# A change to a kernel

A Trainium2 kernel in raw Bass. Each change is traced through the code before it is run; then its result is given, and at the end why.

## The inputs

From the reference program:

~~~python
D_MODEL = 2048
BATCH = 1
SEQ = 256
DEPTH = 1
N_META = 16
CONV_CH = D_MODEL
CONV_WIDTH = 31
GLA_HEADS = 4
GLA_DK = D_MODEL // 2 // GLA_HEADS
GLA_DV = D_MODEL // GLA_HEADS
GLA_GATE_RANK = 16
GLA_TAU = 16.0
GLA_CHUNK = 64
PEER_HEADS = 8
PEER_NKEYS = 128
PEER_N = PEER_NKEYS * PEER_NKEYS
PEER_DK = 256
PEER_TOPK = 16
PEER_TOKEN_BLOCK = 128
EPS = 1e-6
COL_CONV = 2 * CONV_CH
COL_Q = GLA_HEADS * GLA_DK
COL_K = GLA_HEADS * GLA_DK
COL_V = GLA_HEADS * GLA_DV
COL_R = GLA_HEADS * GLA_DV
COL_A = GLA_GATE_RANK
COL_MERGE = 2 * D_MODEL
COL_TOTAL = COL_CONV + COL_Q + COL_K + COL_V + COL_R + COL_A + COL_MERGE
N_MEM = 256
N_MIXERS = 2
EXPAND = 2
INNER = EXPAND * D_MODEL
XA_HEADS = 4
XA_WIDTH = INNER // 4
XA_DIM = XA_WIDTH // XA_HEADS
MIX_WIDTH = INNER - XA_WIDTH
DN_HEAD_DIM = 128
DN_V_HEADS = MIX_WIDTH // DN_HEAD_DIM
DN_QK_HEADS = DN_V_HEADS // 2
DN_QK_WIDTH = DN_QK_HEADS * DN_HEAD_DIM
DN_CONV = 4
DN_CHUNK = 64
SB_HEAD_DIM = 128
SB_BLOCK = 128
def setup_inputs(seed=0):
    out = dict(first_inputs(seed))
    for name, value in second_inputs(seed + 1).items():
        if name != "x":
            out[name + "_2"] = value
    return out
def setup_inputs(seed=0):
    import zlib
    import numpy as np
    out = dict(_drawn_inputs(seed))
    spreads = {}
    factors = {'conv_ln_g': 2.966,
     'conv_ln_b': 3.087,
     'gla_norm_g': 3.449,
     'norm_g_2': 3.802,
     'mem_norm_g_2': 8.0,
     'xa_q_norm_g_2': 8.0,
     'xa_k_norm_g_2': 8.0,
     'dn_out_norm_g_2': 6.136}
    for name, (base, spread) in spreads.items():
        noise = np.random.default_rng([zlib.crc32(name.encode()), seed]).standard_normal(out[name].shape)
        drawn = base * np.exp(spread * noise) if base else spread * noise
        out[name] = __import__('jax').numpy.asarray(drawn.astype(out[name].dtype))
    for name, factor in factors.items():
        out[name] = (out[name] * factor).astype(out[name].dtype)
    return out
~~~

## The kernel

This version passes the check below. Parts that the changes do not touch are left out, as marked.

~~~python
import itertools
import math
from contextlib import ExitStack, contextmanager
import concourse.bass as bass
from concourse import mybir
F32 = mybir.dt.float32
U32 = mybir.dt.uint32
ALU = mybir.AluOpType
ACT = mybir.ActivationFunctionType
AX = mybir.AxisListType
ds = bass.ds
P = 128
D = 2048
# ... lines 14 to 17 left out
MT = TX // P
# ... lines 19 to 37 left out
GSUB = 16
PH, NKEY, PTOP = 8, 128, 16
CD = 1280
DH = 128
# ... lines 42 to 63 left out
def build(nc, a, out):
# ... lines 65 to 84 left out
    with outer:
# ... lines 86 to 91 left out
        iota = tensor("iota", [P, NKEY])
# ... lines 93 to 98 left out
        mem = tensor("mem", [P, MEM])
# ... lines 100 to 108 left out
        def load_panels(sp, source, turns, g0, first=1):
# ... lines 110 to 126 left out
        NT, NSUB = 2 * GH, GC // GSUB
        FS = 5
        first = [x for j in range(KT) for x in (("a", j), ("b", j))]
# ... lines 130 to 142 left out
        rT, bT, S = spot(16896, KT, TX), spot(20992, NT, T), spot(23168, NT, GDV)
# ... lines 144 to 169 left out
        with phase() as c:
# ... lines 171 to 183 left out
            with nc.Block() as block:
# ... lines 185 to 427 left out
                def _(act):
                    at = [2 * KT]
                    def evict_to(upto):
                        for n in range(at[0], upto):
# ... lines 432 to 435 left out
                            if kind in "kq":
                                nc.scalar.activation(kq[:, t if kind == "k" else NT + t, :], src[:, 0:T], ACT.Copy).then_inc(kq_out, 1)
                            elif kind == "v":
                                nc.scalar.activation(vm[:, t, :], src[:, 0:NM], ACT.Copy).then_inc(v_out, 1)
                                nc.scalar.activation(vT[:, t, :], src[:, NM:T], ACT.Copy).then_inc(v_out, 1)
# ... lines 441 to 454 left out
                    def fade(x, src, by):
                        nc.scalar.activation(x, src, ACT.Exp, scale=1.0 / GTAU).then_inc(by, 1)
                    def kt_evict(n, L):
                        act.wait_ge(kt_done, n + 1)
                        nc.scalar.activation(kdt[0:L, :, :], PS[0:L, 0:2, :].rearrange("p b (t n) -> p (b t) n", n=P),
                                             ACT.Copy).then_inc(kt_out, 1)
                    def vt_evict(n, L):
                        act.wait_ge(vt_done, n + 1)
                        nc.scalar.activation(vt[0:L, :, :], PS[0:L, 0:4, :], ACT.Copy).then_inc(vt_out, 1)
                    def o_norm(n):
# ... lines 465 to 470 left out
                        nc.scalar.activation(rsn[:, 0, :], ssn, ACT.Sqrt, bias=eps_c[:, :], scale=1.0 / GDV).then_inc(o_roots, 1)
                    def o_evict(n):
                        act.wait_ge(o_inv, n + 1)
                        for h in range(GH):
                            nc.scalar.activation(o_tok[:, h, :], PS[:, h, :], ACT.Copy, scale=rsn[:, 1, h:h + 1]).then_inc(o_out, 1)
# ... lines 476 to 482 left out
                    for m, rows in enumerate((P, P, NM)):
                        nc.scalar.activation(ss[0:rows, 1, m:m + 1], ss[0:rows, 0, m:m + 1], ACT.Sqrt,
                                             bias=eps_c[0:rows, :], scale=1.0 / D).then_inc(rt_done, 1)
                    act.wait_ge(par_in, 16)
                    for k in range(1, KT, 2):
                        act.wait_ge(tr, k + 1)
                        nc.scalar.activation(xT[:, k, :], PS[:, norm_bank(k), 0:T], ACT.Copy,
                                             scale=pcol("norm1_g", k)).then_inc(ev_act, 1)
# ... lines 491 to 496 left out
                    nc.scalar.activation(alT, PS[0:GRANK, 0, 0:T], ACT.Copy).then_inc(al_out, 1)
                    for half in range(2):
                        evict_to(34 + 2 * half)
                        tb, col, _ = PAR["b_alpha"]
                        for t in range(4 * half, 4 * half + 4):
                            act.wait_ge(z_ready, t + 1)
                            nc.scalar.activation(bT[:, t, :], PS[:, t % 4, 0:T], ACT.Identity,
                                                 bias=par[:, tb, col + t:col + t + 1]).then_inc(z_out, 1)
                    act.wait_ge(z_out, NT)
                    nc.scalar.activation(ls, bT, ACT.Abs).then_inc(lg, 1)
                    act.wait_ge(lg, 1)
                    nc.scalar.activation(ls, ls, ACT.Exp, scale=-1.0).then_inc(lg, 1)
                    act.wait_ge(lg, 2)
                    nc.scalar.activation(ls, ls, ACT.Ln, bias=1.0).then_inc(lg, 1)
# ... lines 511 to 524 left out
                    nc.scalar.activation(rstd, PS[:, 1, 0:TX], ACT.Sqrt, bias=eps_c[:, :], scale=1.0 / D).then_inc(root, 1)
                    evict_to(54)
                    act.wait_ge(normed, 1)
                    for k in range(KT):
                        nc.scalar.activation(conv_y[:, k, :], conv_y[:, k, :], ACT.Silu, bias=pcol("conv_ln_b", k),
                                             scale=pcol("conv_ln_g", k)).then_inc(conv_act, 1)
# ... lines 531 to 557 left out
                def _(dve):
# ... lines 559 to 582 left out
                    def chunk_diffs(n):
# ... lines 584 to 589 left out
                        for sub in range(NSUB):
# ... lines 591 to 596 left out
                            ins = nc.vector.tensor_tensor(qs[:, :, sub * GSUB:w], b[:, :, sub * GSUB:w],
                                                          r.broadcast_to([P, NT, GSUB]), ALU.subtract)
                        ins.then_inc(diffs, 1)
                    def ks_mul(n, half):
                        k0 = NM + n * GC
                        for sub in range(NSUB):
                            w = (sub + 1) * GSUB
                            x = ks(half, sub)
                            ins = nc.vector.tensor_tensor(x, x, kq[:, NT // 2 * half:NT // 2 * (half + 1), k0:k0 + w], ALU.mult)
                        ins.then_inc(muls, 1)
# ... lines 607 to 626 left out
                    def state(n, half):
                        dve.wait_ge(s_done, 2 * n + half + 1)
                        for t in range(4 * half, 4 * half + 4):
                            if n == 0:
                                ins = nc.vector.tensor_copy(S[:, t, :], PS[:, t % 4, :])
                            else:
                                ins = nc.vector.scalar_tensor_tensor(S[:, t, :], S[:, t, :], dec[:, t, :], PS[:, t % 4, :],
                                                                     ALU.mult, ALU.add)
                        ins.then_inc(s_out, 1)
# ... lines 636 to 644 left out
                    nc.vector.tensor_tensor_reduce(out=S[:, 0:4, :].rearrange("p t n -> p (t n)"), in0=xtok[:, 1, :], in1=xtok[:, 1, :],
                                                   scale=1.0, scalar=0.0, op0=ALU.mult, op1=ALU.add,
# ... lines 647 to 665 left out
                    done = 0
                    tb, col, _ = PAR["conv_b"]
                    for g in range(KT // 2):
                        dve.wait_ge(glu, 2 * g + 2)
                        for tap in range(CONV_W):
                            for j in (2 * g, 2 * g + 1):
                                src = hp[:, j % 4, tap:tap + TX]
                                w = cw[:, tap * KT + j:tap * KT + j + 1]
                                if tap == 0:
                                    ins = nc.vector.tensor_scalar(acc[:, j % 4, :], src, w, par[:, tb, col + j:col + j + 1],
                                                                  ALU.mult, ALU.add)
                                else:
                                    dve.wait_ge(taps_done, done - 1)
                                    dst = acc[:, j % 4, :] if tap < CONV_W - 1 else conv_y[:, j, :]
                                    ins = nc.vector.scalar_tensor_tensor(dst, src, w, acc[:, j % 4, :], ALU.mult, ALU.add)
                                ins.then_inc(taps_done, 1)
# ... lines 682 to 699 left out
                    nc.vector.tensor_tensor(conv_y, conv_y, mu.unsqueeze(1).broadcast_to([P, KT, TX]), ALU.subtract).then_inc(centred, 1)
# ... lines 701 to 712 left out
                    nc.vector.tensor_tensor(conv_y, conv_y, rstd.unsqueeze(1).broadcast_to([P, KT, TX]), ALU.mult).then_inc(normed, 1)
# ... lines 714 to 739 left out
        HN, US, GS, VS, OS = MT * PH, 4, 4, 4, 4
# ... lines 741 to 745 left out
        W1 = spot(4096, NKEY, P)
        weights_of = (W0, W1)
        Ug = spot(12544, US, D)
        mem_tok, kraw, grow = spot(16640, MT, D), spot(20736, 2 * PH, P), spot(33536, D)
        keyT, memT = spot(31488, 2 * PH, P), spot(27392, KT, TX)
        scores = (spot(33536, PH, 2 * NKEY), spot(25344, PH, 2 * NKEY))
        q2T = spot(22272, 2, 2, TX)
        first, second = spot(22272, OS, NKEY), spot(22272 + OS * NKEY, OS, NKEY)
        Vg = spot(23296, GS, CG)
        Vd = spot(23296 + GS * CG, VS, CD)
        assert 23296 + GS * CG + VS * CD <= 31488
# ... lines 757 to 763 left out
        keys, wall, turned = piece(MT, 2, P), piece(MT, P), piece(3, P)
        ex, den, rden = piece(HN, PTOP), piece(HN), piece(HN)
        dots, gel, negmax = piece(2, PTOP), piece(PTOP), piece(HN)
        assert _o[0] <= 22272
        _o[0] = 23296
        sw2, cand, cand2 = piece(2, NKEY), piece(PTOP * PTOP), piece(PTOP * PTOP)
        val, idxf, posf, best = piece(2, PTOP), piece(2, PTOP), piece(2, PTOP), piece(HN, PTOP)
        hot, ssp, ssm = piece(2, PTOP, PTOP), piece(MT, 8), piece(2, MT)
        rs2, ssf = piece(2, MT), piece(6, MT)
        assert _o[0] <= 25344
        LOWEST = -3.0e38
        LINKS = 20
        WS = 5
        wts = ring[:, :, :, :].rearrange("p s k n -> p (s k n)")[:, 0:WS * KT * P].rearrange("p (s k n) -> p s k n", k=KT, n=P)
        wt_in = [sem(f"wt_in{s}") for s in range(WS)]
        ab_in = sem("wab_in")
# ... lines 780 to 797 stand in the diff
            vg_in = [sem(f"vg_in{s}") for s in range(GS)]
            vd_in = [sem(f"vd_in{s}") for s in range(VS)]
            with nc.Block() as block:
                @block.sync
                def _(sp):
                    for m in range(MT):
                        sp.dma_start(mem_tok[:, m, :], a["mem_2"][0, m * P:(m + 1) * P, :]).then_inc(m_in, 16)
                    load_panels(sp, wout_panel, 2, G_WO)
                    load_panels(sp, wq_panel, 2, G_WQ, 0)
                    load_turn(sp, kvk_panel, 0, G_KK)
                    load_turn(sp, kvv_panel, 0, G_KV)
                    sp.wait_ge(found, HN)
                    sp.wait_ge(tile_ready, KV_END)
                    for i in range(NKEY):
                        if i >= VS:
                            sp.wait_ge(vd_used, i - VS + 1)
                        sp.dma_start(Vd[:, i % VS, :], a["peer_vd"][i * P:(i + 1) * P, :]).then_inc(vd_in[i % VS], 16)
                        if i == 80:
                            sp.wait_ge(vd_used, 32)
                            sp.dma_start(frow, a["normf_g"].unsqueeze(0).broadcast_to([P, D])).then_inc(f_in, 16)
                            sp.dma_start(wab, a["dn_ab"]).then_inc(ab_in, 16)
                    for s in range(WS):
                        sp.wait_ge(vd_used, min(16 * (s + 1), NKEY - 1))
                        sp.dma_start(wts[:, s, :, :], a["dn_tiles"][48 + s]).then_inc(wt_in[s], 16)
                @block.gpsimd
                def _(pool):
                    for m in range(MT):
                        nc.gpsimd.dma_start(h_tok[:, m, :], a["x"][0, m * P:(m + 1) * P, :]).then_inc(x_in, 16)
                    for n, name in enumerate(("peer_k1", "peer_k2")):
                        nc.gpsimd.dma_start(kraw[:, n * PH:(n + 1) * PH, :],
                                            a[name][0].rearrange("h n d -> n h d")).then_inc(k_in, 16)
                    nc.gpsimd.dma_start(grow, a["norm2_g"][0:1, :].broadcast_to([P, D])).then_inc(g_in, 16)
                    for n in range(HN):
                        pool.wait_ge(found, n + 1)
                        for j in range(PTOP):
                            at = n * PTOP + j
                            if at >= US:
                                pool.wait_ge(u_used, at - US + 1)
                                pool.sem_inc(pool_step, 1)
                            nc.gpsimd.indirect_dma_start(
                                Ug[:, at % US, :], None, a["peer_u"][0],
                                bass.IndirectOffsetOnAxis(ap=idx[:, n, j:j + 1], axis=0)).then_inc(u_in[at % US], 16)
                    pool.wait_ge(exp_ready, HN)
# ... lines 841 to 846 stand in the diff
                            nc.gpsimd.indirect_dma_start(
                                Vg[:, at % GS, :], None, a["peer_vg"],
                                bass.IndirectOffsetOnAxis(ap=idx[:, n, j:j + 1], axis=0)).then_inc(vg_in[at % GS], 16)
                    pool.wait_ge(x_in, 32)
                    pool.wait_ge(k_in, 32)
                    pool.wait_ge(g_in, 16)
                @block.tensor
                def _(pe):
                    def h_transposes(p):
                        pe.wait_ge(h_added, 2 * p + 2)
                        if p == 0:
                            pe.wait_ge(kt_out, 1)
                        elif p >= 2:
# ... lines 860 to 865 left out
                    def mem_transposes(n):
# ... lines 867 to 869 left out
                        elif n >= 2:
# ... lines 871 to 876 left out
                    for p in range(2 * RING):
# ... lines 878 to 887 left out
                        if p == 0:
                            pe.wait_ge(k_in, 32)
                            for n in range(2 * PH):
# ... lines 891 to 898 left out
                    def score_products(h):
# ... lines 900 to 903 left out
                        elif h >= 2:
                            pe.wait_ge(sc_out, 2 * h - 2)
                        for m in range(MT):
                            for side in range(2):
# ... lines 908 to 911 left out
                    for h in range(PH):
                        s = h % RING
                        pe.wait_ge(slot_loaded[s], 16 * (G_WQ // RING + 1 + h // RING))
                        for side in range(2):
# ... lines 916 to 920 left out
                            for k in range(KT):
# ... lines 922 to 926 left out
                                last = nc.tensor.matmul(PS[:, n % 4, 0:TX], ring[:, s, k, side * P:(side + 1) * P], xnT[:, k, :],
                                                        start=(k == 0), stop=(k == KT - 1))
                            last.then_inc(tile_ready, 1)
                            if h and side == 0:
                                score_products(h - 1)
                    score_products(PH - 1)
                    pe.wait_ge(mt_out, KT)
                    for s in range(RING):
                        pe.wait_ge(slot_loaded[s], 16 * (G_KK // RING + 1))
                        for h in range(TPP):
                            t = s * TPP + h
                            if t < 4:
                                pe.wait_ge(q_out, 2 * PH - 3 + t)
                            else:
                                pe.wait_ge(kk_taken, t - 3)
# ... lines 942 to 945 left out
                    for s in range(RING):
                        pe.wait_ge(slot_loaded[s], 16 * (G_KV // RING + 1))
                        for m in range(MT):
                            t = s * MT + m
                            if t < 4:
                                pe.wait_ge(kk_taken, TPI - 3 + t)
                            else:
                                pe.wait_ge(kv_taken, t - 3)
# ... lines 954 to 957 left out
                    def pick_transposes(m):
                        pe.wait_ge(found, PH * (m + 1))
                        if m == 0:
                            pe.wait_ge(sc_out, 2 * PH)
                        else:
                            pe.wait_ge(it_out, m)
                        for side in range(2):
                            nc.tensor.transpose(PS[:, 5, side * P:(side + 1) * P], keys[:, m, side, :], ident[:, :])
                        pe.wait_ge(w_ready, PH * (m + 1))
                        nc.tensor.transpose(PS[:, 5, 2 * P:3 * P], wall[:, m, :], ident[:, :]).then_inc(it_done, 1)
                    def dense(i, m):
                        pe.wait_ge(vd_in[i % VS], 16 * (i // VS + 1))
                        if i == 0:
                            pe.wait_ge(w_out, NKEY // 4 * (m + 1))
                            if m == 0:
                                pe.wait_ge(kv_taken, TPI)
                                pe.wait_ge(sc_out, 2 * PH)
                        for at in range(0, CD, BANK):
                            w = min(BANK, CD - at)
                            to = PS[:, 2 * m + at // BANK, :] if w == BANK else PS[:, 4 + m, 0:w]
                            last = nc.tensor.matmul(to, weights_of[m][:, i, :], Vd[:, i % VS, at:at + w],
                                                    start=(i == 0), stop=(i == NKEY - 1))
                        return last
                    for m in range(MT):
                        pick_transposes(m)
                        for t in range(P):
# ... lines 984 to 990 stand in the diff
                            if m and t % 32 == 31:
                                dense(t // 32, 0)
                    for i in range(NKEY):
                        if i >= VS:
                            dense(i, 0)
                        last = dense(i, 1)
                        if i < NKEY - 1:
                            last.then_inc(vd_used, 1)
                        else:
                            last.then_inc(y_dense, 1)
# ... lines 1001 to 1010 left out
                def _(act):
                    def h_evict(p):
                        act.wait_ge(ht_done, p + 1)
                        for k in range(2):
                            nc.scalar.activation(xnT[:, 2 * p + k, :], PS[:, 4 + p % 2, k * TX:(k + 1) * TX], ACT.Copy,
                                                 scale=pcol("norm2_g", 2 * p + k)).then_inc(ht_out, 1)
# ... lines 1017 to 1021 left out
                    def mem_evict(n):
                        act.wait_ge(mt_done, n + 1)
                        for k in range(2):
                            nc.scalar.activation(memT[:, 2 * n + k, :], PS[:, 6 + n % 2, k * TX:(k + 1) * TX], ACT.Copy,
                                                 scale=pcol("mem_norm_g_2", 2 * n + k)).then_inc(mt_out, 1)
                    for p in range(2 * RING):
                        if p == 1:
                            act.wait_ge(kt_tr, 1)
                            nc.scalar.activation(keyT, PS[:, 4:8, :].rearrange("p b (t n) -> p (b t) n", n=P), ACT.Copy).then_inc(kt_out, 1)
# ... lines 1031 to 1035 left out
                            nc.scalar.activation(ssm[:, 1, :], ssm[:, 0, :], ACT.Sqrt, bias=eps_c[:, :], scale=1.0 / D).then_inc(m_roots, 1)
                        if p == 2:
                            act.wait_ge(m_scale, 1)
                            for m in range(MT):
                                nc.scalar.activation(mem_tok[:, m, :], mem_tok[:, m, :], ACT.Copy,
                                                     scale=ssm[:, 0, m:m + 1]).then_inc(m_scaled, 1)
# ... lines 1042 to 1051 left out
                    nc.scalar.activation(rs2[:, 1, :], rs2[:, 0, :], ACT.Sqrt, bias=eps_c[:, :], scale=1.0 / D).then_inc(h_roots, 1)
                    def score_evict(h):
# ... lines 1054 to 1057 left out
                        for m in range(MT):
                            nc.scalar.activation(scores[m][:, h, :], PS[:, 4 + h % 2, m * 2 * NKEY:(m + 1) * 2 * NKEY], ACT.Copy,
                                                 scale=rs2[:, 0, m:m + 1]).then_inc(sc_out, 1)
                    def gates(n):
                        act.wait_ge(max_ready, n + 1)
                        nc.scalar.activation(ex[:, n, :], best[:, n, :], ACT.Exp, bias=negmax[:, n:n + 1],
                                             accum_out=den[:, n:n + 1]).then_inc(exp_ready, 1)
                    def gelu(n):
                        act.wait_ge(u_used, PTOP * (n + 1))
                        if n:
                            act.wait_ge(w_ready, n)
                        nc.scalar.activation(gel, dots[:, n % 2, :], ACT.Gelu).then_inc(gelu_ready, 1)
                    def w_evict(g):
                        m, t = divmod(4 * g, P)
                        act.wait_ge(oh_used, 4 * g + 4)
                        nc.scalar.activation(weights_of[m][:, :, t:t + 4].rearrange("p i t -> p t i"),
                                             PS[:, 6 + g % 2, :].rearrange("p (t i) -> p t i", i=NKEY), ACT.Copy).then_inc(w_out, 1)
# ... lines 1075 to 1082 stand in the diff
                            if h >= 2:
                                act.wait_ge(sc_done, h - 1)
                            nc.scalar.activation(q2T[:, h % 2, side, :], PS[:, (2 * h + side) % 4, 0:TX], ACT.Copy).then_inc(q_out, 1)
                            if h and side == 0:
                                score_evict(h - 1)
                        if h in (4, 6):
                            gates(h // 2 - 2)
# ... lines 1090 to 1098 stand in the diff
                                nc.scalar.activation(kx[:, t, :], PS[:, t % 4, 0:TX], ACT.Copy).then_inc(kk_taken, 1)
                        if n in (4, 5):
                            for t in range(4 * (n - 4), 4 * (n - 3)):
                                act.wait_ge(tile_ready, TPI + TPP * G_KV + t + 1)
# ... lines 1103 to 1118 stand in the diff
                        act.wait_ge(y_added, 2 * m + 2)
                        if m:
                            act.wait_ge(f_squares, 2)
                        total(0, h_tok, m)
                        act.wait_ge(f_squares, 2 * m + 1)
                        nc.scalar.activation(ssf[:, 2, m:m + 1], ssf[:, 0, m:m + 1], ACT.Sqrt, bias=eps_c[:, :], scale=1.0 / D).then_inc(f_roots, 1)
                        act.wait_ge(y_ready, m + 1)
                        total(1, y_tok, m)
                        act.wait_ge(f_chain, 3 * m + 2)
                        nc.scalar.activation(ssf[:, 4, m:m + 1], ssf[:, 1, m:m + 1], ACT.Sqrt, bias=eps_c[:, :], scale=1.0 / D).then_inc(f_roots, 1)
                    for k in range(1, KT, 4):
                        act.wait_ge(nt_done, k // 2 + 1)
                        for j in (k - 1, k):
                            nc.scalar.activation(hT[:, j, :], PS[:, j // 2, (j % 2) * TX:(j % 2 + 1) * TX], ACT.Copy,
                                                 scale=pcol("norm_g_2", j)).then_inc(nt_out, 1)
                @block.vector
                def _(dve):
# ... lines 1136 to 1153 left out
                    def search(n):
                        m, h = divmod(n, PH)
                        src = scores[m][:, h, :].rearrange("p (s k) -> p s k", s=2)
                        at = [n * LINKS]
                        def then(ins):
                            at[0] += 1
                            ins.then_inc(chain, 1)
# ... lines 1161 to 1178 left out
                        for side in range(2):
                            yield from top16(val[:, side, :], keyi[:, side, :], src[:, side, :], sw2[:, side, :])
                        dve.wait_ge(chain, at[0])
                        then(nc.vector.tensor_copy(idxf, keyi[:, :, :]))
                        then(nc.vector.tensor_tensor(cand.rearrange("p (a b) -> p a b", b=PTOP),
                                                     val[:, 0, :].unsqueeze(2).broadcast_to([P, PTOP, PTOP]),
                                                     val[:, 1, :].unsqueeze(1).broadcast_to([P, PTOP, PTOP]), ALU.add))
# ... lines 1186 to 1191 left out
                        then(nc.vector.tensor_scalar(posi[:, 2, :], posi[:, 0, :], PTOP - 1, None, ALU.bitwise_and))
# ... lines 1193 to 1196 left out
                        then(nc.vector.tensor_tensor(hot, posf.unsqueeze(3).broadcast_to([P, 2, PTOP, PTOP]),
                                                     iota[:, 0:PTOP].unsqueeze(1).unsqueeze(1).broadcast_to([P, 2, PTOP, PTOP]),
                                                     ALU.is_equal))
                        yield
                        dve.wait_ge(chain, at[0])
                        then(nc.vector.tensor_tensor(hot, hot, idxf.unsqueeze(2).broadcast_to([P, 2, PTOP, PTOP]), ALU.mult))
                        yield
                        dve.wait_ge(chain, at[0])
                        picked = keys[:, m, :, h * PTOP:(h + 1) * PTOP]
                        then(nc.vector.tensor_reduce(picked, hot, axis=AX.X, op=ALU.add))
                        yield
                        dve.wait_ge(chain, at[0])
                        nc.vector.scalar_tensor_tensor(idx[:, n, :], picked[:, 0, :], float(NKEY), picked[:, 1, :],
                                                       ALU.mult, ALU.add).then_inc(found, 1)
                        assert at[0] == LINKS * (n + 1), at
                    def weights(n):
                        m, h = divmod(n, PH)
                        dve.wait_ge(exp_ready, n + 1)
                        nc.vector.reciprocal(rden[:, n:n + 1], den[:, n:n + 1]).then_inc(den_ready, 1)
                        dve.wait_ge(den_ready, n + 1)
# ... lines 1217 to 1231 stand in the diff
                    for n in range(HN):
                        runs = beside.get(n, ())
                        steps = itertools.chain.from_iterable(search(later) for later in runs)
                        for j in range(PTOP):
                            at = n * PTOP + j
                            dve.wait_ge(u_in[at % US], 16 * (at // US + 1))
                            nc.vector.tensor_tensor_reduce(out=Ug[:, at % US, :], in0=Ug[:, at % US, :],
                                                           in1=xn_tok[:, n // PH, :], scale=1.0, scalar=0.0, op0=ALU.mult,
                                                           op1=ALU.add, accum_out=dots[:, n % 2, j:j + 1]).then_inc(u_used, 1)
                            if j == 2 and n:
# ... lines 1242 to 1255 stand in the diff
                            at = n * PTOP + j
                            hc = h_tok[:, m, CD:D]
                            dve.wait_ge(vg_in[at % GS], 16 * (at // GS + 1))
                            if at:
                                dve.wait_ge(vg_used, at)
                            nc.vector.scalar_tensor_tensor(hc, Vg[:, at % GS, :], wall[:, m, h * PTOP + j:h * PTOP + j + 1], hc,
                                                           ALU.mult, ALU.add).then_inc(vg_used, 1)
                    dve.wait_ge(y_dense, 1)
                    dve.wait_ge(f_in, 16)
                    def add_dense(m):
# ... lines 1266 to 1336 left out
        before = [{kind: sum(1 for x in tiles[:n] if x[0] == kind) for kind in "xcz"} for n in range(NTILE + 1)]
# ... lines 1338 to 1341 left out
        for i in range(NG):
# ... lines 1343 to 1349 left out
            for name, n in inner:
# ... lines 1351 to 1353 left out
                done = upto
# ... lines 1355 to 1384 left out
        SC, XS = DH ** -0.5, XD ** -0.5
# ... lines 1386 to 1406 left out
        with phase() as c:
# ... lines 1408 to 1421 left out
            with nc.Block() as block:
# ... lines 1423 to 1452 left out
                def _(pool):
                    at = [0]
                    def link(ins):
                        at[0] += 1
                        ins.then_inc(mchain, 1)
# ... lines 1458 to 1475 left out
                    for i in range(NG):
                        for l in range(LEV):
                            for m in range(MT):
# ... lines 1479 to 1484 left out
                                nc.gpsimd.tensor_tensor(No[:, m, :, :], NT_[:, m, :, :],
                                                        lev[:, l:l + 1, :].broadcast_to([P, VG, P]), ALU.mult).then_inc(no_ready, 1)
                @block.tensor
                def _(pe):
                    at = [0, 0]
                    def fill(name):
                        assert plan[at[0]][0] == name, (plan[at[0]], name)
                        at[0] += 1
                        while at[1] < upto[at[0] - 1]:
# ... lines 1494 to 1504 left out
                            ins = nc.tensor.matmul(bank_of(n), wts[:, n % WS, k, :], hT[:, k, :], start=(k == 0),
                                                   stop=(k == KT - 1))
                            if k == KT - 1:
                                ins.then_inc(tile_done, 1)
# ... lines 1509 to 1699 left out
                def _(act):
                    at = [0]
                    def drain(name):
                        for n in range(at[0], finished_before(name)):
                            kind, _, dst = tiles[n]
                            had = before[n][kind]
                            if kind == "x":
                                act.wait_ge(tile_done, n // 2 * 2 + 2)
                                nc.scalar.activation(A2[:, dst, :], bank_of(n), ACT.Copy).then_inc(xq_taken, 1)
# ... lines 1709 to 1721 left out
                    def norm_roots(n):
                        _, per, scale, _ = norm_jobs[n]
# ... lines 1724 to 1736 left out
                    def out_roots(i):
# ... lines 1738 to 1740 left out
                        nc.scalar.activation(rto[:, :, :], PS[:, 4:6, :].rearrange("p b (t n) -> p (b t) n", n=TX), ACT.Sqrt,
                                             bias=eps_c[:, :], scale=1.0 / DH).then_inc(o_roots, 1)
# ... lines 1743 to 1769 left out
                    for h in range(XH):
                        for m in range(MT):
                            n = MT * h + m
                            act.wait_ge(mx, 2 * MT * (h + 1))
                            nc.scalar.activation(xs[:, n, :], PS[:, 4, m * TX:(m + 1) * TX], ACT.Exp,
                                                 bias=red[:, 1, n:n + 1], scale=XS, accum_out=red[:, 2, n:n + 1]).then_inc(e_done, 1)
# ... lines 1776 to 1857 left out
                def _(dve):
                    at = [0]
                    def evict(n):
                        kind, wt, dst = tiles[n]
                        had = before[n][kind]
                        if kind == "c":
# ... lines 1864 to 1867 left out
                            for d in range(DCONV):
                                j = PD - d
                                tap = dcw[:, j * (CQKV // P) + wt:j * (CQKV // P) + wt + 1]
                                if d == 0:
                                    ins = nc.vector.tensor_scalar(to, src, tap, None, ALU.mult)
                                else:
                                    dve.wait_ge(conv_chain, DCONV * had + d)
                                    ins = nc.vector.scalar_tensor_tensor(to[:, d:], src[:, 0:TX - d], tap, to[:, d:],
# ... lines 1876 to 1941 left out
                    for i in range(NG):
# ... lines 1943 to 1988 left out
                        for l in range(1, LEV):
                            for m in range(MT):
                                dve.wait_ge(y_done, i * ((LEV - 1) * MT) + ((l - 1) * MT + m + 1))
                                y = cols4(YT[:, m, :, :], l, 1)
                                ins = nc.vector.tensor_tensor(y, y, packed4(4 + m, l), ALU.subtract)
                                if l < LEV - 1:
                                    ins.then_inc(fixed, 1)
                                    y = cols4(Y[:, m, :, :], l, 0)
                                    ins = nc.vector.tensor_tensor(y, y, packed4(2 + m, l), ALU.subtract)
# ... lines 1998 to 2044 left out
    for at, w in ((C_MERGE, w_co), (C_MERGE + D, w_go)):
# ... lines 2046 to 2050 left out
    for name, (t, at, rows) in PAR.items():
# ... lines 2052 to 2070 left out
~~~

## The check

Each version is built for the chip and then run in the instruction-level simulator with its race detector on. The run must end, and the outputs must be finite and agree with the reference within bounds. A version can fail by a data race, a semaphore race, a deadlock, NaN or inf, wrong values, a read of memory that it has not written, or a refusal by the build. The simulator fills memory that was never written with NaN and refuses most reads of bytes that still belong to an earlier tile.

## Change 1, to the kernel above

~~~diff
--- before.py
+++ after.py
@@ -780,18 +780,24 @@
         wab = spot(4096 + 3200, KT, AB)
         beside = {0: (2, 3), 1: (4, 5), 2: (6, 7)}
         beside.update({n: (n + 5,) for n in range(3, HN - 5)})
-        FIRST_HOT = 12
+        FIRST_HOT = PH + 1
+        STEPS = (HN - FIRST_HOT) * PTOP
+        def hot_tokens(at):
+            s = at - FIRST_HOT * PTOP
+            return range(s * P // STEPS, (s + 1) * P // STEPS) if s >= 0 else range(0)
         with phase() as c:
             (x_in, g_in, k_in, m_in, f_in, kt_tr, kt_out, h_added, h_squares, ht_done, ht_out, m_squares, m_roots,
              m_scale, m_scaled, mt_done, mt_out, h_sum, h_roots, h_scale, xn_done, q_out, sc_done, sc_out, chain, max_ready,
-             exp_ready, found, den_ready, u_used, gelu_ready, w_ready, kk_taken, kv_taken, it_done, it_out, oh_ready, oh_used, w_done,
+             exp_ready, found, den_ready, u_used, gelu_ready, w_ready, kk_taken, kv_taken, it_done, it_out, hot_chain, hot_act,
+             hot_dve, hot_pool, oh_used, w_done,
              w_out, vd_used, vg_used, y_dense, y_added, f_squares, f_roots, f_scale, y_ready, f_chain, xn2_ready, nt_done,
              nt_out, pool_step, dve_step, pe_step) = (sem("p_" + n) for n in (
                 "x_in", "norm2_in", "keys_in", "mem_in", "normf_in", "keys_transposed", "keys_out", "h_added", "h_squares",
                 "h_transposed", "h_transposed_out", "mem_squares", "mem_roots", "mem_scale", "mem_scaled", "mem_transposed", "mem_out", "h_sum",
                 "h_roots", "h_scale", "xn_done", "q_out", "scores_done", "scores_out", "search_chain", "max_ready", "exp_ready",
                 "found", "den_ready", "u_used", "gelu_ready", "weights_ready", "kk_taken", "kv_taken", "picks_transposed",
-                "picks_out", "onehot_ready", "onehot_used", "scatter_done", "scatter_out", "vd_used", "vg_used", "y_dense",
+                "picks_out", "onehot_chain", "onehot_act", "onehot_dve", "onehot_pool", "onehot_used", "scatter_done",
+                "scatter_out", "vd_used", "vg_used", "y_dense",
                 "y_added", "f_squares", "f_roots", "f_scale", "y_ready", "f_chain", "xn2_ready", "xn2_transposed", "hT_out", "pool_step",
                 "dve_step", "pe_step"))
             u_in = [sem(f"u_in{s}") for s in range(US)]
@@ -841,6 +847,12 @@
                     for n in range(HN):
                         for j in range(PTOP):
                             at = n * PTOP + j
+                            if at == GS:
+                                for t in range(3, P, 4):
+                                    pool.wait_ge(it_out, MT)
+                                    pool.wait_ge(oh_used, P + t - OS + 1)
+                                    nc.gpsimd.tensor_scalar(second[:, t % OS, :], iota[:, :], turned[:, 1, t:t + 1], None,
+                                                            ALU.is_equal).then_inc(hot_pool, 1)
                             if at >= GS:
                                 pool.wait_ge(vg_used, at - GS + 1)
                                 pool.sem_inc(pool_step, 1)
@@ -984,7 +996,14 @@
                             n = m * P + t
                             if t % 4 == 0 and n >= 8:
                                 pe.wait_ge(w_out, n // 4 - 1)
-                            pe.wait_ge(oh_ready, n + 1)
+                            if m == 0:
+                                pe.wait_ge(hot_act, n + 1)
+                            else:
+                                pe.wait_ge(hot_dve, t + 1)
+                                if t % 4 == 2:
+                                    pe.wait_ge(hot_act, P + t // 4 + 1)
+                                elif t % 4 == 3:
+                                    pe.wait_ge(hot_pool, t // 4 + 1)
                             last = nc.tensor.matmul(PS[:, 6 + (n // 4) % 2, (t % 4) * P:(t % 4 + 1) * P], second[:, n % OS, :],
                                                     first[:, n % OS, :], start=True, stop=True)
                             last.then_inc(oh_used, 1)
@@ -1075,8 +1094,24 @@
                     def picks_evict(m):
                         act.wait_ge(it_done, m + 1)
                         if m:
-                            act.wait_ge(oh_ready, P * m)
+                            act.wait_ge(hot_act, P)
                         nc.scalar.activation(turned, PS[:, 5, 0:3 * P].rearrange("p (a n) -> p a n", n=P), ACT.Copy).then_inc(it_out, 1)
+                    links = [0]
+                    def chained(ins):
+                        links[0] += 1
+                        ins.then_inc(hot_chain, 1)
+                        act.wait_ge(hot_chain, links[0])
+                    def hot(x, side, t):
+                        chained(nc.scalar.activation(x, iota[:, :], ACT.Abs, bias=turned[:, side, t:t + 1], scale=-1.0))
+                        return nc.scalar.activation(x, x, ACT.Relu, bias=1.0, scale=-1.0)
+                    def hots(t):
+                        act.wait_ge(it_out, 1)
+                        if t >= OS:
+                            act.wait_ge(oh_used, t - OS + 1)
+                        x = first[:, t % OS, :]
+                        chained(hot(x, 0, t))
+                        nc.scalar.activation(x, x, ACT.Copy, scale=turned[:, 2, t:t + 1])
+                        hot(second[:, t % OS, :], 1, t).then_inc(hot_act, 1)
                     for h in range(PH):
                         for side in range(2):
                             act.wait_ge(tile_ready, TPI + TPP * G_WQ + 2 * h + side + 1)
@@ -1090,9 +1125,6 @@
                     score_evict(PH - 1)
                     done = 2
                     for n in range(HN):
-                        for later in beside.get(n, ()):
-                            gates(later)
-                            done += 1
                         if n in (2, 3):
                             for t in range(4 * (n - 2), 4 * (n - 1)):
                                 act.wait_ge(tile_ready, TPI + TPP * G_KK + t + 1)
@@ -1103,16 +1135,27 @@
                                 act.wait_ge(found, PH)
                                 nc.scalar.activation(vx[:, t % MT, (t // MT) * PW:(t // MT + 1) * PW], PS[:, t % 4, 0:PW],
                                                      ACT.Copy).then_inc(kv_taken, 1)
-                        if n == FIRST_HOT - 2:
+                        if n == PH:
                             picks_evict(0)
-                        if n >= FIRST_HOT:
-                            for g in range(8 * (n - FIRST_HOT), 8 * (n - FIRST_HOT) + 8):
-                                w_evict(g)
+                        for j in range(PTOP):
+                            for t in hot_tokens(n * PTOP + j):
+                                hots(t)
+                                if t % 4 == 3 and t > 3:
+                                    w_evict(t // 4 - 1)
+                        for later in beside.get(n, ()):
+                            gates(later)
+                            done += 1
                         gelu(n)
                     assert done == HN
+                    w_evict(P // 4 - 1)
                     picks_evict(1)
-                    for g in range(P // 4, MT * P // 4):
-                        w_evict(g)
+                    act.wait_ge(it_out, MT)
+                    for t in range(2, P, 4):
+                        act.wait_ge(oh_used, P + t - OS + 1)
+                        hot(second[:, t % OS, :], 1, t).then_inc(hot_act, 1)
+                        if t > 2:
+                            w_evict((P + t) // 4 - 1)
+                    w_evict(MT * P // 4 - 1)
                     def total(n, src, m):
                         nc.scalar.activation(junk, src[:, m, :], ACT.Square, accum_out=ssf[:, n, m:m + 1]).then_inc(f_squares, 1)
                     for m in range(MT):
@@ -1217,15 +1260,16 @@
                         dve.wait_ge(gelu_ready, n + 1)
                         nc.vector.scalar_tensor_tensor(wall[:, m, h * PTOP:(h + 1) * PTOP], gel, rden[:, n:n + 1], ex[:, n, :],
                                                        ALU.mult, ALU.mult).then_inc(w_ready, 1)
-                    def one_hots(n):
-                        m, t = divmod(n, P)
-                        if t == 0:
-                            dve.wait_ge(it_out, m + 1)
-                        if n >= OS:
-                            dve.wait_ge(oh_used, n - OS + 1)
-                        nc.vector.tensor_scalar(second[:, n % OS, :], iota[:, :], turned[:, 1, t:t + 1], None, ALU.is_equal)
-                        nc.vector.tensor_scalar(first[:, n % OS, :], iota[:, :], turned[:, 0, t:t + 1], turned[:, 2, t:t + 1],
-                                                ALU.is_equal, ALU.mult).then_inc(oh_ready, 1)
+                    def one_hots(t):
+                        if t % 4 == 0:
+                            dve.wait_ge(oh_used, P + t + 1 - OS + 1)
+                            nc.vector.tensor_tensor(second[:, 0:2, :], iota[:, :].unsqueeze(1).broadcast_to([P, 2, NKEY]),
+                                                    turned[:, 1, t:t + 2].unsqueeze(2).broadcast_to([P, 2, NKEY]),
+                                                    ALU.is_equal)
+                        elif t % 4 > 1:
+                            dve.wait_ge(oh_used, P + t - OS + 1)
+                        nc.vector.tensor_scalar(first[:, t % OS, :], iota[:, :], turned[:, 0, t:t + 1], turned[:, 2, t:t + 1],
+                                                ALU.is_equal, ALU.mult).then_inc(hot_dve, 1)
                     for n in range(2):
                         for _ in search(n):
                             pass
@@ -1242,14 +1286,12 @@
                                 weights(n - 1)
                             for _ in range(len(runs) + (j % 4 == 3)):
                                 next(steps, None)
-                            if n >= FIRST_HOT:
-                                for t in range(2):
-                                    one_hots(2 * (at - FIRST_HOT * PTOP) + t)
                         for _ in steps:
                             pass
                     weights(HN - 1)
-                    for n in range(P, MT * P):
-                        one_hots(n)
+                    dve.wait_ge(it_out, MT)
+                    for t in range(P):
+                        one_hots(t)
                     for n in range(HN):
                         m, h = divmod(n, PH)
                         for j in range(PTOP):
~~~

### Trace

1. Hunks in order.
 - Setup: `FIRST_HOT` 12 → `PH + 1` = 9; `STEPS` = 7*16 = 112; new `hot_tokens`; `oh_ready` becomes `hot_chain, hot_act, hot_dve, hot_pool`.
 - Pool: at `at == GS`, 32 `tensor_scalar` writes of `second[:, t % OS]` for t = 3, 7, ..., 127.
 - PE: the one-hot wait is split among `hot_act`, `hot_dve`, `hot_pool`.
 - ACT helpers: `picks_evict` waits `hot_act`; new `chained`, `hot`, `hots`.
 - ACT loop: `gates` moves later; `picks_evict(0)` moves to n = 8; `w_evict` is spread out.
 - ACT tail: 32 `second` slots for m = 1 among the evictions.
 - DVE: `one_hots` serves m = 1 only, and leaves the search loop.

2. Names and counts. One variable becomes four and one name string becomes four (`onehot_chain` to `onehot_pool`), so the unpacking matches. The phase gains three semaphores. The total cannot be formed from the printed lines, though the visible lists are far under 256. The ACT function `hot` is local to its block, so the DVE `hot` piece in `search` keeps its meaning.

3. `hot_tokens`. s = 0 gives range(0, 1); s = 6 gives range(6, 8); s = 111 gives range(126, 128). The ranges are contiguous and cover 0..127 once. s < 0 gives nothing, so ACT does no hots before n = 9, after `picks_evict(0)` at n = 8.

4. Can ACT hang at n = 8? It waits `it_done` 1. PE needs `found` 8 and `w_ready` 8. `w_ready` 8 is `weights(7)`, run by DVE at n = 8, j = 2; it needs `exp_ready` 8 (gates(7) was at ACT n = 2) and `gelu_ready` 8 (ACT n = 7). PE has passed the K and V products because ACT evicted them at n = 2..5. Nothing there waits on ACT's later work.

5. Moved `gates`. At n = 10, `gates(15)` follows the hots. DVE's `search(15)` runs in its n = 10 and needs only gelu(9) from ACT, issued one trip before. The order 0, 1, 2..15 is unchanged, so `weights` still reads `exp_ready` n+1 correctly, and `done` reaches 2 + 14 = 16. At n = 4 the V eviction waits `found` 8, from DVE n = 2, with no dependence on the moved gates(9).

6. Did the K evictions at n = 2 lean on gates(6) and gates(7), which waited `max_ready` 8? `kx` is now written after gates(5) only. Its address is in lines left out. `Vd` ends by 31488 and the 2048-word `keyT` occupies 31488..33536, followed by `scores[0]` at 33536. `vx` carries an explicit `found` wait, which suits `scores[0]`, and `kx` would suit dead `keyT`. This is inference, and remains a small open risk.

7. m = 0 hots, first trips. t = 0: Abs(turned − iota) into `first[0]`, `hot_chain` 1; Relu(1 − x), `hot_chain` 2; Copy scaled by `turned[:, 2]`; Abs into `second[0]`, `hot_chain` 3; Relu raises `hot_act` to 1. Every in-place read follows a wait on its own writer. Chain values are exact: 3 per token, 384 at the end, then 416 after the tail; `taps_done` already goes near 496.
 Does PE see the Copy, which carries no increment? `hot_act` comes from a later ACT instruction, and the Trainium skill's PSUM page gives ScalarE a strict FIFO queue. Between the two stands the wait for the second Abs, also later in that queue. The old DVE pair likewise incremented only on the second write. Ordered.

8. Values. iota and picks are integers 0..127, so Abs is 0 or at least 1, and Relu(1 − Abs) is exactly 1 or 0. The ScalarE page gives func(scale * in + bias) in one fp32 FMA, and bias and scale may be per-partition operands. The result equals `is_equal`, then times the weight. `bias=1.0` is already used with Ln.

9. Slots and banks for m = 0. hots(4) waits `oh_used` 1, the consumer of slot 0. At t = 7, `w_evict(0)` waits `oh_used` 4. PE n = 8 returns to bank 6 and waits `w_out` 1: issued at t = 7. PE n = 124 waits `w_out` 30: `w_evict(29)` came at t = 123. t = 127 gives g = 30, then `w_evict(31)` after the loop. No cycle: hots(7) itself needs only `oh_used` 4.

10. Earlier start: who else owns the bytes at n = 9? `first` and `second` occupy 22272..23296, formerly `q2T`. PE read `q2T` in `score_products`, before the pick transposes whose `it_done` ACT waited for. Closed by that in-order PE chain. W0's declaration is left out, but `wts` slots over `ring` are refilled at `vd_used` 16*(s+1), and one slot is 16 rows of 128, which fits W0 on `ring`. The ring's last products precede every one-hot matmul on PE, and `w_evict(0)` waits for those.

11. Turnover. `picks_evict(1)` waits `it_done` 2 and `hot_act` 128. `turned` was read only by ACT before this; Pool and DVE wait `it_out` 2. `w_ready` 16 comes from DVE `weights(15)`, which now precedes all its one-hots. No hang. W1 spans 4096..20480, over Ug, but gelu(15) waited `u_used` 256 before `w_evict(32)`.

12. m = 1 by hand. DVE t = 0 waits `oh_used` 126: tokens 124 and 125, the old users of slots 0 and 1, are consumed. It writes `second[0:2]` and `first[0]`; `hot_dve` 1. t = 1 writes `first[1]`, covered by the same wait. t = 2 waits 127, t = 3 waits 128. ACT t = 2 waits 127 and raises `hot_act` to 129; PE waits 128 + 0 + 1 = 129. Pool t = 3 waits 128 and raises `hot_pool` to 1; PE waits 1.
 Middle: DVE t = 64 waits 190, so token 189 (slot 1) is consumed. ACT t = 66 waits 191 and gives `hot_act` 145 = 128 + 16 + 1.
 Last: Pool t = 127 gives `hot_pool` 32; PE wants 32. `hot_act` ends at 160, as PE at t = 126 wants.
 Each slot of `second` has one writer in m = 1, so writers do not meet.

13. m = 1 evictions. ACT t = 6 evicts g = 134//4 − 1 = 32, waiting `oh_used` 132; token 131 needs Pool's first one-hot. PE n = 128 wants `w_out` 31, n = 132 wants 32, n = 136 wants 33. t = 126 evicts 62, then 63 follows. `dense(0, 0)` at t = 31 wants `w_out` 32: issued before `picks_evict(1)`. Its `vd_in` load depends on `found` and `tile_ready` only.

14. Can Pool block the others? Before at = 4 it waits `exp_ready` 16 and issues four Vg gathers that wait for no consumer. After the 32 one-hots it resumes with `vg_used`; DVE reaches those adds after its own one-hots, which need Pool's slots already made. No cycle.

15. Operand rules. Pool touches `iota`, `turned`, `second`, all SBUF, never PSUM. DVE's `tensor_tensor` is_equal with broadcasts has the form of `search`'s hot compare; both operands span all partitions. The Trainium skill does not say whether Pool takes `is_equal` with a pointer scalar in `tensor_scalar`; nothing printed forbids it.

16. Weighing. No fault was followed to a failure. The riskiest new access is the three-engine sharing of `second` in m = 1; it is closed by `oh_used` at P + t − 3 (P + t − 2 for the pair) and by PE's separate waits. What remains open is `kx`'s unseen placement and the Pool operation. The forecast is a pass.

Verdict before the run: it passes the check (chance of passing: 83 in 100).

### Result

The version passed the check. It also gave the right result on a Trainium2 chip.

## Why change 1 passed

A near version failed with a data race:

~~~text
RaceCondition: Single-core race (core 0)
READ(mem) without proper synchronization with prior op WRITE(mem) which is Activation instruction #998, but this READ is only synchronized with Activation instructions through #996.
Prior Instruction I-12615 : ACT Activation wait:S[p_onehot_act]>=128 out=[dt.float32@mem_set+21504:[[35584, 128], [1, 384]]] in=[dt.float32@PS_set+2560:[[4096, 128], [1, 384]], 0, 1, 0] func=ActivationFunctionType.Copy  update:S[p_picks_out]++1
[cut]
~~~

From that version to this one:

~~~diff
--- before.py
+++ after.py
@@ -1150,4 +1150,5 @@
                     w_evict(P // 4 - 1)
                     picks_evict(1)
+                    act.wait_ge(it_out, MT)
                     for t in range(2, P, 4):
                         act.wait_ge(oh_used, P + t - OS + 1)
~~~

The easiest place to break was ACT reading its own fresh output. `picks_evict(1)` rewrites `turned` and raises `it_out` to 2. The tail then calls `hot(second[:, t % OS, :], 1, t)`, whose Abs takes `bias=turned[:, side, t:t + 1]` on the same engine. Between them stands `act.wait_ge(it_out, MT)`, the one line the near version lacks.

Its message names the write: a Copy of 128 x 384 waiting `S[p_onehot_act]>=128` and updating `p_picks_out`, which is `picks_evict(1)`. The read's own line is cut; likely it is the first tail Abs, t = 2. Its remaining wait, `oh_used` 127, counts tokens PE consumed earlier in the m = 0 pass, so it says nothing of the rewrite. That agrees with "only synchronized with Activation instructions through #996", while the write is #998.

The rule comes from the message: program order on ACT does not make its write safe to read. The Trainium skill's VectorE page supports it, with stale same-engine reads measured, including a ScalarE accumulator output used as the next op's `scale` operand. For the other readers, DVE waits `it_out` MT before `one_hots`, Pool before each of its own, and the m = 0 `hots` wait `it_out` 1.

The trace in hindsight. Step 12 carried the forecast: its `oh_used`, `hot_act` and `hot_pool` values recount correctly. The closest call was missed: step 11 says "Pool and DVE wait `it_out` 2" and omits ACT's own wait, and step 16 ranks the sharing of `second` as riskiest. Step 7 closes in-place chains with waits, but takes the uncounted Copy as finished from strict queue order, which is issue order on the page; the run accepted it. Steps 6 and 10 leaned on left-out placements (`kx`, W0). The simulator result closes step 6's `kx` doubt for the simulator, and the simulator and chip runs settle step 15's: Pool took `is_equal` with a pointer scalar.

To carry over. When one-hot building moves onto the engine that also evicts its operand, check that engine's own wait on the eviction's semaphore, as well as the waits of the other readers.
